# A change to a kernel

A Trainium2 kernel in raw Bass. Each change is traced through the code before it is run; then its result is given, and at the end why.

## The inputs

From the reference program:

~~~python
D_MODEL = 1024
BATCH = 1
SEQ = 256
DEPTH = 1
DEC_BATCH = 8
DEC_SEQ = 1
PAST_LEN = 1024
PAGE_SIZE = 128
CONV_WIDTH = D_MODEL // 4
CONV_K = 3
ATTN_HEAD_DIM = 64
ATTN_HEADS = (D_MODEL - CONV_WIDTH) // ATTN_HEAD_DIM
ATTN_WIDTH = ATTN_HEADS * ATTN_HEAD_DIM
D_MIX = CONV_WIDTH + ATTN_WIDTH
D_IN_PROJ = 3 * CONV_WIDTH + 3 * ATTN_WIDTH
DILATED_PATTERNS = ((128, 1), (512, 4), (2048, 16))
WINDOW_MAX = max(w for w, _ in DILATED_PATTERNS)
ATTN_SCALE = 1.0 / math.sqrt(ATTN_HEAD_DIM)
N_BUCKETS = 32
MAX_DISTANCE = WINDOW_MAX
MEM_TOKENS = 256
MEM_HEADS = 4
MEM_HEAD_DIM = D_MODEL // MEM_HEADS
MEM_WIDTH = MEM_HEADS * MEM_HEAD_DIM
MEM_SCALE = 1.0 / math.sqrt(MEM_HEAD_DIM)
N_EXPERTS = 32
TOP_K = 4
D_FF = D_MODEL
SWIGLU_LIMIT = 7.0
SWIGLU_ALPHA = 1.702
EXPERT_BLOCK = 128
LN_EPS = 1e-5
DEEPNORM_ALPHA = (2 * DEPTH) ** 0.25
DEEPNORM_BETA = (8 * DEPTH) ** -0.25
NEG_INF = -1e30
kernel_name = 'hymba_conv_dilated_attn_moe_decoder_step'
~~~

The reference program's inputs, by name, type and shape:

~~~text
x_prompt: float32 [1, 256, 1024]
x_sample: float32 [8, 1, 1024]
mem_prompt: float32 [1, 256, 1024]
cache_win_k: float32 [1, 8, 1024, 12, 64]
cache_win_v: float32 [1, 8, 1024, 12, 64]
state_conv: float32 [1, 8, 2, 256]
cache_mem_k: float32 [1, 8, 256, 4, 256]
cache_mem_v: float32 [1, 8, 256, 4, 256]
rel_bias_table: float32 [32, 12]
w_in: float32 [1, 1024, 3072]
w_conv: float32 [1, 3, 256]
w_out: float32 [1, 1024, 1024]
ln1_g: float32 [1, 1024]
ln1_b: float32 [1, 1024]
w_mem_q: float32 [1, 1024, 1024]
w_mem_k: float32 [1, 1024, 1024]
w_mem_v: float32 [1, 1024, 1024]
w_mem_o: float32 [1, 1024, 1024]
ln2_g: float32 [1, 1024]
ln2_b: float32 [1, 1024]
w_router: float32 [1, 1024, 32]
b_router: float32 [1, 32]
w_gate_up: float32 [1, 32, 1024, 2048]
b_gate_up: float32 [1, 32, 2048]
w_down: float32 [1, 32, 1024, 1024]
b_down: float32 [1, 32, 1024]
ln3_g: float32 [1, 1024]
ln3_b: float32 [1, 1024]
~~~

## The kernel

This version passes the check below. Parts that the changes do not touch are left out, as marked.

~~~python
import math
from contextlib import ExitStack
import numpy as np
import concourse.bass as bass
from concourse import mybir
F32 = mybir.dt.float32
BF16 = mybir.dt.bfloat16
F32R = mybir.dt.float32r
I32 = mybir.dt.int32
ALU = mybir.AluOpType
ACT = mybir.ActivationFunctionType
AX = mybir.AxisListType
P = 128
D = 1024
DC = D // P
NP_ = 256
NS = 8
T = NP_ + NS
TCH = [(0, P), (P, P), (2 * P, NS)]
CW = 256
H = 12
E = 64
AW = H * E
HP = H // 2
NPROJ = 3 * CW + 3 * AW
MH = 4
MT = 256
NX = 32
TOPK = 4
SLOTS = 64
EPS = 1e-5
ALPHA = 2 ** 0.25
PAST = 1024
# ... lines 34 to 39 stand in the diff
MEM_PAIRS = (2, 0, 3, 1)
BY_DVE = (4, 0, 1, 2, 3)
BY_POOL = (5, 6, 7)
BY_ACT = (5, 6)
GB0, GC0, HH0, Q0, K0, V0 = 0, 2, 4, 6, 12, 18
def reach(d):
    return sum(1 for w, s in PATTERNS if 0 <= d <= w and d % s == 0)
def bucket(d):
    half = 16
    if d < half:
        return d
    f = np.log(np.float32(d) / np.float32(half)) / np.float32(math.log(2048 / half)) * np.float32(half)
    return min(half + int(f), 31)
def sample_positions():
    pos = [p for p in range(PAST) if reach(PAST - p)]
    return pos
def constants():
    parts = {}
    parts["ident"] = np.eye(P)
    parts["before"] = np.triu(np.ones((P, P)), 1)
    parts["iota"] = np.tile(np.arange(1, SLOTS + 1), (P, 2))
    own = np.zeros((P, NS * H))
    for b in range(NS):
        own[b, b * H:(b + 1) * H] = 1
    parts["own"] = own
# ... lines 65 to 89 left out
    return s
STREAM = stream()
AT = {key: n for n, key in enumerate(STREAM)}
NPRE = len(STREAM)
FILL = {1: 0, 2: 1, 4: 2, 5: 3, 7: 4, 8: 5, 10: 6, 11: 7}
PER_EXPERT = 12
ESLOTS = 16
ROUND = 4 * PER_EXPERT
def decoder_layer(nc, x_prompt, x_sample, mem_prompt, cache_win_k, cache_win_v, state_conv, cache_mem_k,
                  cache_mem_v, rel_bias_table, w_in, w_conv, w_out, ln1_g, ln1_b, w_mem_q, w_mem_k, w_mem_v,
                  w_mem_o, ln2_g, ln2_b, w_router, b_router, w_gate_up, b_gate_up, w_down, b_down, ln3_g,
                  ln3_b, const, y_prompt, y_sample, o_wk, o_wv, o_conv, o_mk, o_mv, o_sk, o_sv, o_sconv):
    ctx = ExitStack()
    with ctx:
        def sem(name):
            return ctx.enter_context(nc.semaphore(name))
        ring = ctx.enter_context(nc.sbuf_tensor("ring", [P, RING, 2048], F32))
        LATE = 2 * AW + H * 256 + 2 * D + 2 * 512 + 2 * 512
        ARENA = 28590 - LATE
        arena = ctx.enter_context(nc.sbuf_tensor("arena", [P, ARENA], F32))
        with ExitStack() as early:
            x_split = early.enter_context(nc.sbuf_tensor("x_split", [P, 2, DC, T], F32R))
            w_split = early.enter_context(nc.sbuf_tensor("w_split", [P, 2, 2, 1024], F32R))
        assert 2 * DC * T + 4 * 1024 <= LATE
        late = ctx.enter_context(nc.sbuf_tensor("late", [P, LATE], F32))
# ... lines 115 to 121 stand in the diff
        top = [0]
        def region(n):
            a = top[0]
            top[0] += n
            return a
        def view(a, *dims):
            n = int(np.prod(dims))
            v = arena[:, a:a + n] if a < ARENA else late[:, a - ARENA:a - ARENA + n]
            if len(dims) == 2:
                return v.rearrange("p (a b) -> p a b", a=dims[0])
            if len(dims) == 3:
                return v.rearrange("p (a b c) -> p a b c", a=dims[0], b=dims[1])
            return v
        a_const = region(NCONST)
        cst = view(a_const, NCONST)
        def con(name):
            a, n = CONST_AT[name]
            return cst[:, a:a + n]
        ident = con("ident")
        a_small = region(700)
        small = view(a_small, 700)
        cut = [0]
        def tiny(n):
            a = cut[0]
            cut[0] += n
            assert cut[0] <= 700
            return small[:, a:a + n]
        a_xT = region(DC * T)
        xT = view(a_xT, DC, T)
        a_xh = region(3 * D)
        xh = view(a_xh, 3, D)
        a_bgu = region(2 * D)
        bgu = view(a_bgu, 2 * D)
# ... lines 155 to 164 left out
        memkT = view(a_memT, DC, MT)
        memk_nat = view(a_xh, 2, D)
        qs_nat = view(a_xh + 2 * D, D)
        a_ss = region(200)
        ssc = view(a_ss, 200)
        assert top[0] <= ARENA, (top[0], ARENA)
        top[0] = ARENA
        a_vnat = region(2 * AW)
        vnat = view(a_vnat, 2, AW)
        a_bias = region(H * 256)
        bias = view(a_bias, H, 256)
        a_memv = region(2 * D)
        memv = view(a_memv, 2, D)
        a_lg = region(2 * 512)
        lg = view(a_lg, 2, 512)
        a_pt = region(2 * 512)
        pt = view(a_pt, 2, 512)
        assert top[0] == ARENA + LATE
        x_hi, x_lo = ([x_split[:, i, c, :] for c in range(DC)] for i in range(2))
        w_hi, w_lo = ([w_split[:, b, i, :] for b in range(2)] for i in range(2))
        b_row = view(a_xh + D, 384)
        es = view(a_bias, 264)
        pts = view(a_bias + 264, 2, 128)
        selfw = view(a_bias + 264 + 256, 128)
        avs = view(a_bias + 264 + 384, 2, D)
# ... lines 190 to 198 stand in the diff
        mv = tiny(6).rearrange("p (t n) -> p t n", t=3)
        rstd = tiny(6).rearrange("p (t n) -> p t n", t=3)
        tab = tiny(H)
        tab8 = tiny(NS * H)
        bsm = tiny(2 * H).rearrange("p (c h) -> p c h", c=2)
        brc = tiny(1)
        bself = tiny(1)
        warm = tiny(2)
        sself = tiny(1)
        dself = tiny(H)
        a_low = a_small + cut[0]
        tiny(P)
        beforeb, onesb = (arena[:, a_low + 64 * i:a_low + 64 * i + 64].bitcast(BF16) for i in range(2))
        m0 = a_proj
        xTe = view(m0, DC, P)
        g2 = view(m0 + 1024, 512)
        u2 = view(m0 + 1536, 512)
        sg_ = view(m0 + 2048, 512)
        act_ = view(m0 + 2560, 512)
        actT = view(m0 + 3072, 4, P)
        yb = view(m0 + 3584, 2, 512)
        wr = view(m0 + 4608, DC, NX)
        g3 = view(m0 + 4864, 2, D)
        m1 = m0 + 4864 + 2 * D
        assert m1 + 768 + 2 * T + 2 * SLOTS <= a_mix + DC * T
# ... lines 224 to 235 left out
        extra = [view(a, 2048) for a in (a_memT, a_memv, a_lg, a_bias + D)]
        yo = view(a_bias, 3, D)
# ... lines 238 to 242 left out
        s_par = sem("s_par")
# ... lines 244 to 263 left out
        s_bt = sem("s_bt")
        s_bt_out = sem("s_bt_out")
        s_bscr = sem("s_bscr")
        s_bias = sem("s_bias")
# ... lines 268 to 368 left out
        def reader_done(eng, n):
# ... lines 370 to 376 left out
            elif what in GROUP0:
                if i % 2 == 0:
                    eng.wait_ge(s_half, GROUP0[what] + i // 2 + 1 - GROUP0["wmv"])
                else:
                    per = 2 if what in ("wmv", "wmk") else 4
                    eng.wait_ge(s_dn, TILE0[what] + per * (i // 2 + 1))
# ... lines 383 to 423 left out
        def _(sp):
            sp.dma_start(ident, const[:, 0:P]).then_inc(s_ident, 16)
            for j in range(2):
# ... lines 427 to 429 left out
                if j == 0:
                    sp.dma_start(xh[0:NS, 2, :], x_sample.rearrange("b s d -> (b s) d")).then_inc(s_ident, 16)
            sp.dma_start(cst[:, P:NCONST], const[:, P:NCONST]).then_inc(s_const, 16)
            sp.dma_start(tab[0:NX, :], rel_bias_table).then_inc(s_const, 16)
            sp.dma_start(xh[0:2 * NS, 0, 0:CW], state_conv[0].rearrange("b k c -> (b k) c")).then_inc(s_const, 16)
            for n, (what, i) in enumerate(STREAM):
# ... lines 436 to 459 left out
            def item_load(e0, m):
                e, i = e0 + m // PER_EXPERT, m % PER_EXPERT
                dst, done = expert_slot(m), expert_landed(m)
                if i < 8:
                    src = gate_rows[bass.ds(e, 1), i * P:(i + 1) * P, :].rearrange("a p n -> (a p) n")
                    sp.dma_start(dst, src).then_inc(done, 16)
                else:
                    src = down_rows[bass.ds(e, 1), (i - 8) * 2 * P:(i - 7) * 2 * P, :].rearrange(
# ... lines 468 to 502 left out
            sp.wait_ge(s_nsw, 4)
            rounds = sp.value_load(nswi[0:1, 1:2], min_val=8, max_val=40)
            with sp.If(rounds > NX // 4):
                with sp.Fori(NX // 4, rounds) as r:
                    round_loads((r % 8) * 4, (r - 1) * 4)
            yp = y_prompt[0].rearrange("(k p) n -> p k n", p=P)
            for t in (LORDER[1], LORDER[0], LORDER[2]):
                if t == LORDER[0]:
                    sp.wait_ge(s_y1, 2)
                else:
                    sp.wait_ge(s_yo, 1 if t == LORDER[1] else 2)
                if t < 2:
                    sp.dma_start(yp[:, t, :], yo[:, t, :]).then_inc(s_yst, 16)
                else:
                    sp.dma_start(y_sample.rearrange("b s d -> (b s) d"), yo[0:NS, 2, :]).then_inc(s_yst, 16)
            sp.wait_ge(s_yst, 16 * 3)
            sp.wait_ge(s_stored, 16 * 5)
            sp.wait_ge(s_kvst, 16 * 4)
            sp.wait_ge(s_mst, 16 * 2)
        @block.gpsimd
        def _(pool):
            nc.gpsimd.memset(tab[NX:NX + 1, :], 1.0).then_inc(s_zero, 1)
            pool.wait_ge(s_zero, 1)
            nc.gpsimd.memset(bgu, 0.0).then_inc(s_zero, 1)
            pool.wait_ge(s_const, 48)
# ... lines 528 to 544 stand in the diff
                dst = ring[:, n % RING, 0:2 * width].rearrange("p (b n) -> p b n", b=2)
                pool.dma_start(dst, src[2 * i:2 * i + 2].unsqueeze(0).broadcast_to((P, 2, width))).then_inc(
                    done, 16)
            def products(kq, kk, width, b):
                arrived(pool, (kq, b // 2))
                arrived(pool, (kk, b))
                q = slot((kq, b // 2))[:, (b % 2) * width:(b % 2 + 1) * width]
                k = halves((kk, b))[:, :, 0:width]
                nc.gpsimd.tensor_tensor(k, k, q.unsqueeze(1).broadcast_to((P, 2, width)), ALU.mult).then_inc(
                    s_kq, 1)
            pool.wait_ge(s_nat_out, 1)
            pool.dma_start(scratch_q, qs_nat[0:NS, 0:AW]).then_inc(s_qscr, 16)
            pool.wait_ge(s_qscr, 16)
            for b in range(NS):
                if b % 2 == 0:
                    spread("qb", scratch_q, AW, b // 2, s_spread)
                products("qb", "wk", AW, b)
            pool.wait_ge(s_nat_out, 7)
            rows = lambda o: o[0, 0].rearrange("s h e -> s (h e)").rearrange("(k p) n -> p k n", p=P)
            flat = lambda o: o[0, :, 0].rearrange("b h e -> b (h e)")
            pool.dma_start(rows(o_wv), vnat).then_inc(s_kvst, 16)
            pool.dma_start(rows(o_wk), knat).then_inc(s_kvst, 16)
            pool.dma_start(flat(o_sk), ks_nat[0:NS, :]).then_inc(s_kvst, 16)
            pool.dma_start(flat(o_sv), vs_nat[0:NS, :]).then_inc(s_kvst, 16)
            with nc.allow_non_contiguous_dma(reason="conv rows, one element per channel"):
# ... lines 570 to 577 left out
            with nc.allow_non_contiguous_dma(reason="one score per row"):
# ... lines 579 to 587 left out
            for i in MEM_PAIRS:
                spread("mqb", scratch_mq, D, i, s_mq[i])
            for b in BY_POOL:
                products("mqb", "mk", D, b)
# ... lines 592 to 594 left out
            pool.dma_start(g3[:, 0, :], ln3_g.broadcast_to((P, D))).then_inc(s_g3, 16)
            pool.dma_start(g3[:, 1, :], ln3_b.broadcast_to((P, D))).then_inc(s_g3, 16)
# ... lines 597 to 600 left out
            pool.wait_ge(s_xh, 7)
            nc.gpsimd.tensor_tensor(y1, y1, g3[:, 0, :], ALU.mult).then_inc(s_y1, 1)
            pool.wait_ge(s_y1, 1)
            nc.gpsimd.tensor_tensor(y1, y1, g3[:, 1, :], ALU.add).then_inc(s_y1, 1)
        @block.scalar
        def _(act):
            for c in range(DC):
                act.wait_ge(s_xT, c + 1)
                nc.scalar.copy(xT[:, c, :], ps[:, c % 4, 0:T]).then_inc(s_xT_out, 1)
                act.wait_ge(s_xT_out, c + 1)
                nc.scalar.copy(x_hi[c], xT[:, c, :]).then_inc(s_xhi, 1)
            def dense_out(n, dst, width, scale=1.0):
                act.wait_ge(s_dn, n + 1)
                nc.scalar.activation(dst, ps[:, n % 4, 0:width], ACT.Copy, scale=scale).then_inc(s_dn_out, 1)
            def high_part(p):
                if p >= WPIECES:
                    return
                if p % 2 == 0:
                    arrived(act, ("win", p // 2))
                if p >= 2:
                    piece_used(act, p - 2)
                nc.scalar.copy(w_hi[p % 2], win_piece(p)).then_inc(s_whi, 1)
            high_part(0)
            for g in range(6):
                for p in range(4 * g, 4 * g + 4):
# ... lines 626 to 634 stand in the diff
                parts = ((0, 256), (256, 512)) if wide_ else ((0, 128), (128, 384))
                for c, (a, z) in enumerate(parts):
                    src = ps[:, 4 + b, a:z] if wide_ else lg[:, b, a:z]
                    nc.scalar.activation(lg[:, b, a:z], src, ACT.Exp, bias=nm[:, b, c:c + 1],
                                         accum_out=sm[:, b, c:c + 1]).then_inc(s_ex, 1)
            def pt_out(h, n):
                act.wait_ge(s_pt, h + 1)
                if h >= 2:
                    act.wait_ge(s_av, h - 1)
                nc.scalar.copy(pt[:, h % 2, 0:n], ps[:, 6, 0:n]).then_inc(s_pt_out, 1)
            def av_out(h):
                act.wait_ge(s_av, h + 1)
                r = E * (h % 2)
                nc.scalar.copy(mixT[r:r + E, 2 + h // 2, 0:NP_], ps[r:r + E, 7, 0:NP_]).then_inc(s_av_out, 1)
            for step in range(H + 2):
                if step < H:
                    expo(step, False)
                if 1 <= step <= H:
                    pt_out(step - 1, 384)
                if step >= 2:
                    av_out(step - 2)
                f = FILL.get(step)
                if f is not None and f % 2 == 1:
                    g = f // 2
                    for m in range(2):
# ... lines 660 to 662 left out
            def sample_exp(k, n, own_score):
                act.wait_ge(s_snm, k + 1)
                nc.scalar.activation(es[0:n, 0:256], ps[0:n, 4, 0:256], ACT.Exp, bias=ssm[0:n, 2:3],
                                     accum_out=ssm[0:n, 3:4]).then_inc(s_sex, 1)
                if own_score:
                    nc.scalar.activation(es[0:n, 256:257], ssm[0:n, 0:1], ACT.Exp,
                                         bias=ssm[0:n, 2:3]).then_inc(s_sex, 1)
# ... lines 670 to 674 left out
            def layer_norm(k):
                for t, (_, n) in enumerate(TCH):
# ... lines 677 to 679 left out
                    nc.scalar.activation(xh[0:n, t, :], psf[0:n, 512 * ROWB[t]:512 * ROWB[t] + D], ACT.Identity,
                                         bias=mv[0:n, t, 1:2], scale=rstd[0:n, t, 1:2]).then_inc(s_xh, 1)
                for c in range(0, DC, 2):
                    act.wait_ge(s_lt, DC * k + c + 1)
                    nc.scalar.activation(xT[:, c, :], ps[:, 2 + c % 4, 0:T], ACT.Identity, bias=bcol[k][:, c:c + 1],
                                         scale=gcol[k][:, c:c + 1]).then_inc(s_lt_out, 1)
            def last_layer_norm():
                for i, t in enumerate(LORDER):
                    n = TCH[t][1]
                    act.wait_ge(s_var, 6 + i + 1)
                    nc.scalar.activation(rstd[0:n, t, 0:1], rstd[0:n, t, 0:1], ACT.Sqrt).then_inc(s_sq, 1)
                    if i == 0:
                        act.wait_ge(s_mr, 6 + 1)
                        nc.scalar.activation(yo[0:n, t, :], psf[0:n, 512 * LASTB[t]:512 * LASTB[t] + D],
                                             ACT.Identity, bias=mv[0:n, t, 1:2], scale=rstd[0:n, t, 1:2]).then_inc(
                                                 s_xh, 1)
            def key_sum(b):
                act.wait_ge(s_kq, NS + BY_POOL.index(b) + 1)
                for c in range(2):
                    for h in range(MH):
                        v = halves(("mk", b))[:, c, MT * h:MT * h + MT]
                        to = (c * NS + b) * MH + h
                        ins = nc.scalar.activation(v, v, ACT.Copy, accum_out=ssc[:, to:to + 1])
                ins.then_inc(s_ka, 1)
# ... lines 704 to 710 stand in the diff
                dense_out(n, mqT[:, n - 40, :], T, 1.0 / 16)
            for h in range(H, H + MH + 2):
                if h < H + MH:
                    expo(h, True)
                if H + 1 <= h <= H + MH:
                    pt_out(h - 1, 512)
                if h >= H + 2:
                    act.wait_ge(s_av, h - 1)
                    j = h - 2 - H
                    nc.scalar.copy(mixT[:, 2 * j:2 * j + 2, 0:NP_],
                                   ps[:, 7, :].rearrange("p (c n) -> p c n", c=2)).then_inc(s_av_out, 1)
                if h >= H + MH - 1 and h < H + MH - 1 + len(BY_ACT):
                    key_sum(BY_ACT[h - (H + MH - 1)])
            sample_exp(1, NS * MH, False)
            sample_av_out(1, D)
            nc.scalar.activation(warm[:, 1:2], con("ones")[:, 0:1], ACT.Sqrt)
            layer_norm(1)
            for t, (_, n) in enumerate(TCH):
                act.wait_ge(s_x2, t + 1)
                b = (4, 6, 2)[t]
                nc.scalar.copy(xh[0:n, t, :], psf[0:n, 512 * b:512 * b + D]).then_inc(s_x2_out, 1)
            act.wait_ge(s_rt_out, 3)
            nc.scalar.activation(rex, rex, ACT.Exp).then_inc(s_gex, 1)
            act.wait_ge(s_nsw, 4)
            act.sem_inc(e_yb, 1)
# ... lines 736 to 759 left out
        def _(dve):
            own = [0]
            def link(ins):
                own[0] += 1
                ins.then_inc(dve_own, 1)
                dve.wait_ge(dve_own, own[0])
            dve.wait_ge(s_const, 48)
            def low_parts(p0, p1):
                for p in range(p0, p1):
                    if p % 2 == 0:
                        arrived(dve, ("win", p // 2))
                    dve.wait_ge(s_whi, p + 1)
                    if p >= 2:
                        piece_used(dve, p - 2)
                    nc.vector.tensor_tensor(w_lo[p % 2], win_piece(p), w_hi[p % 2].bitcast(F32),
                                            ALU.subtract).then_inc(s_wlo, 1)
            for c in range(DC):
                dve.wait_ge(s_xhi, c + 1)
                nc.vector.tensor_tensor(x_lo[c], xT[:, c, :], x_hi[c].bitcast(F32), ALU.subtract).then_inc(s_xlo, 1)
            for c in range(DC):
                dve.wait_ge(s_mT, c + 1)
                nc.vector.tensor_copy(memT[:, c, :], ps[:, 4 + c % 4, 0:MT]).then_inc(s_mT_out, 1)
            low_parts(0, 2)
            dve.wait_ge(s_bt, 1)
            nc.vector.tensor_copy(b_row[0:H, :], ps[0:H, 4, 0:384]).then_inc(s_bt_out, 1)
# ... lines 785 to 790 stand in the diff
                nc.vector.tensor_copy(dst, psf[0:n, 512 * b:512 * b + width]).then_inc(s_nat_out, 1)
            low_parts(2, 16)
# ... lines 793 to 800 stand in the diff
            nc.vector.tensor_copy(ul, u[:, :, NP_ - 2:NP_]).then_inc(s_conv, 1)
            link(nc.vector.tensor_scalar(mixT[:, 0, :], u[:, 0, :], wc[:, 2, 0:1], None, ALU.mult))
            low_parts(18, 19)
            link(nc.vector.tensor_scalar(mixT[:, 1, :], u[:, 1, :], wc[:, 2, 1:2], None, ALU.mult))
            for tap, back in ((1, 1), (0, 2)):
                for c in range(2):
                    o = mixT[:, c, back:NP_]
                    link(nc.vector.scalar_tensor_tensor(o, u[:, c, 0:NP_ - back], wc[:, tap, c:c + 1], o,
                                                        ALU.mult, ALU.add))
                    o = mixT[:, c, NP_:T]
                    st = stT[:, c, :].rearrange("p (b k) -> p k b", k=2)[:, tap, :]
                    link(nc.vector.scalar_tensor_tensor(o, st, wc[:, tap, c:c + 1], o, ALU.mult, ALU.add))
                low_parts(20 - tap, 21 - tap)
            link(nc.vector.tensor_tensor(mixT[:, 0:2, :], mixT[:, 0:2, :], proj[:, GB0:GB0 + 2, :], ALU.mult))
            low_parts(21, WPIECES)
            nc.vector.tensor_copy(beforeb, con("before")).then_inc(s_low, 1)
            nc.vector.tensor_copy(onesb, con("ones")).then_inc(s_low, 1)
            rows_out(1, vnat[:, 0, :], P, AW)
            rows_out(2, vnat[:, 1, :], P, AW)
            rows_out(3, vs_nat[0:NS, :], NS, AW)
            rows_out(4, knat[:, 0, :], P, AW)
            rows_out(5, knat[:, 1, :], P, AW)
            rows_out(6, ks_nat[0:NS, :], NS, AW)
            dve.wait_ge(s_nat_out, 7)
            dve.wait_ge(s_qscr, 16)
            q_s = qs_nat[0:NS, 0:AW]
            link(nc.vector.tensor_tensor(q_s, q_s, ks_nat[0:NS, :], ALU.mult))
            nc.vector.tensor_reduce(dself[0:NS, :], q_s.rearrange("p (h e) -> p h e", h=H), AX.X, ALU.add).then_inc(
                s_selfd, 1)
            def head_max(h):
# ... lines 831 to 837 stand in the diff
                    nc.vector.tensor_tensor_reduce(lg[:, b, a:z], ps[:, 4 + b, a:z], bias[:, h, w:256], 1.0, -3e38,
                                                   ALU.add, ALU.max, mx[:, b, c:c + 1]).then_inc(dve_own, 1)
                    own[0] += 1
                dve.wait_ge(dve_own, own[0])
                nc.vector.tensor_scalar(nm[:, b, :], mx[:, b, :], -1.0, None, ALU.mult).then_inc(s_nm, 1)
            def head_norm(h, parts):
                b = h % 2
                dve.wait_ge(s_ex, 2 * h + 2)
                link(nc.vector.reciprocal(rs[:, b, :], sm[:, b, :]))
                for c, (a, z) in enumerate(parts):
                    ins = nc.vector.tensor_scalar(lg[:, b, a:z], lg[:, b, a:z], rs[:, b, c:c + 1], None, ALU.mult)
                    ins.then_inc(s_pn, 1)
            def key_sums(kk, width, heads, b, n_products, done):
                dve.wait_ge(s_kq, n_products)
                n = width // heads
                src = halves((kk, b))[:, :, 0:width].rearrange("p c (h e) -> p c h e", e=n)
                dst = ssc[:, 0:2 * NS * heads].rearrange("p (c b h) -> p c b h", c=2, b=NS)[:, :, b, :]
                nc.vector.tensor_reduce(dst, src, AX.X, ALU.add).then_inc(done, 1)
            def key_scores(b):
                arrived(dve, ("mqb", b // 2))
                arrived(dve, ("mk", b))
                for c in range(2):
                    for h in range(MH):
                        k = halves(("mk", b))[:, c, MT * h:MT * h + MT]
                        q = slot(("mqb", b // 2))[:, (b % 2) * D + MT * h:(b % 2) * D + MT * h + MT]
# ... lines 863 to 940 left out
            def layer_norm(k):
# ... lines 942 to 945 left out
                for c in range(1, DC, 2):
                    dve.wait_ge(s_lt, DC * k + c + 1)
                    nc.vector.tensor_scalar(xT[:, c, :], ps[:, 2 + c % 4, 0:T], gcol[k][:, c:c + 1],
                                            bcol[k][:, c:c + 1], ALU.mult, ALU.add).then_inc(s_lt_odd, 1)
            def last_layer_norm():
                dve.wait_ge(s_g3, 32)
                for i, t in enumerate(LORDER):
                    n = TCH[t][1]
                    stats_of(2, i, t, LASTB[t])
                    if i:
                        nc.vector.scalar_tensor_tensor(
                            yo[0:n, t, :], psf[0:n, 512 * LASTB[t]:512 * LASTB[t] + D], mv[0:n, t, 0:1],
# ... lines 958 to 965 left out
            for c in range(2):
                nc.vector.tensor_tensor(sc4[:, c], sc4[:, c], bsm[:, c, :].unsqueeze(1).broadcast_to((P, NS, H)),
# ... lines 968 to 972 left out
            rows_out(7, qs_nat[0:NS, :], NS, D)
# ... lines 974 to 990 left out
            for b in BY_POOL:
                if b not in BY_ACT:
                    key_sums("mk", D, MH, b, NS + BY_POOL.index(b) + 1, s_kr2)
# ... lines 994 to 1018 left out
            wide = lambda v: v.broadcast_to((P, 3, NX))
# ... lines 1020 to 1037 left out
            nc.vector.scalar_tensor_tensor(posm[0:NS, 2:3, :], ps[0:NS, 1, 192:224].unsqueeze(1), 1.0,
# ... lines 1039 to 1041 left out
            iota4 = con("iota").rearrange("p (a s) -> p a s", a=2).unsqueeze(1).broadcast_to(four)
            def select(q):
                nc.vector.tensor_tensor(Sel, iota4, posm[:, :, bass.ds(q, 2)].unsqueeze(3).broadcast_to(four),
                                        ALU.is_equal).then_inc(e_sel, 1)
            def pick_biases(q):
                nc.vector.tensor_copy(selE, ident[:, bass.ds(q, 2)].unsqueeze(2).broadcast_to((P, 2, SLOTS))
                                      ).then_inc(e_sb, 1)
            def advance(q, n):
                dve.wait_ge(e_sel, n)
                nc.vector.tensor_tensor(SelG, Sel, gat[:, :, bass.ds(q, 2)].unsqueeze(3).broadcast_to(four),
                                        ALU.mult).then_inc(e_selg, 1)
                nc.vector.tensor_scalar(posm[:, :, bass.ds(q, 2)], posm[:, :, bass.ds(q, 2)], -float(SLOTS), None,
# ... lines 1054 to 1058 left out
            for i, (per, at0) in enumerate(((16.0, 16.0), (8.0, 8.0), (8.0, 7.0), (16.0, 15.0))):
                nc.vector.tensor_scalar(nswi[0:1, i:i + 1], over[0:1, :], per, at0, ALU.mult, ALU.add).then_inc(
# ... lines 1061 to 1066 left out
            nc.vector.tensor_tensor(gat, rex, wide(rsum.unsqueeze(2)), ALU.mult).then_inc(s_rt_out, 1)
# ... lines 1068 to 1116 left out
        def _(pe):
            mm = nc.tensor.matmul
            tp = nc.tensor.transpose
            pe.wait_ge(s_ident, 32)
            x2 = halves(("xp", 0))
            for c in range(DC):
                if c % 4 == 0:
                    pe.wait_ge(landed[0] if c else s_x0, 16)
                if c >= 4:
                    pe.wait_ge(s_xT_out, c - 3)
                cols = slice(P * c, P * c + P)
                tp(ps[:, c % 4, 0:P], x2[:, 0, cols], ident)
                tp(ps[:, c % 4, P:2 * P], x2[:, 1, cols], ident)
                tp(ps[:, c % 4, NP_:T], xh[0:NS, 2, cols], ident[0:NS, 0:NS]).then_inc(s_xT, 1)
            arrived(pe, ("mp", 0))
            m2_ = halves(("mp", 0))
            for c in range(DC):
                if c >= 4:
                    pe.wait_ge(s_mT_out, c - 3)
                tp(ps[:, 4 + c % 4, 0:P], m2_[:, 0, P * c:P * c + P], ident)
                tp(ps[:, 4 + c % 4, P:2 * P], m2_[:, 1, P * c:P * c + P], ident).then_inc(s_mT, 1)
            pe.wait_ge(s_mT_out, DC)
            pe.wait_ge(s_const, 48)
            pe.wait_ge(s_zero, 3)
            oh = con("oh")[0:NX + 1, :]
            tb = tab[0:NX + 1, :]
            mm(ps[0:H, 4, 0:384], tb, oh[:, 0:384], start=True, stop=True)
            for c in range(2):
# ... lines 1145 to 1152 stand in the diff
            def dense_half(what, i, tiles):
                arrived(pe, (what, i))
                w = quarters((what, i))
                count = len(tiles)
                n0 = TILE0[what] + count * (i // 2)
                for j in range(count):
                    n = n0 + j
                    if i % 2 == 0 and n >= 4:
                        pe.wait_ge(s_dn_out, n - 3)
                    out, lhs, rhs = tiles[j]
                    for k in range(4):
                        kk = 4 * (i % 2) + k
                        ins = mm(out(n), lhs(w, k, kk), rhs(w, k, kk), start=(kk == 0), stop=(kk == 7))
                    if i % 2:
                        ins.then_inc(s_dn, 1)
                if i % 2 == 0:
                    ins.then_inc(s_half, 1)
            def columns(x):
                return [(lambda n: ps[:, n % 4, 0:T],
                         lambda w, k, kk, j=j: w[:, k, P * j:P * j + P],
                         lambda w, k, kk: x[:, kk, :]) for j in range(4)]
            def token_rows(x):
                return [(lambda n: ps[:, n % 4, :],
                         lambda w, k, kk, m=m: x[:, kk, P * m:P * m + P],
                         lambda w, k, kk: w[:, k, :]) for m in range(2)]
            def win_half(i):
                for p in (2 * i, 2 * i + 1):
                    pe.wait_ge(s_wlo, p + 1)
                    for j in range(4):
                        n = 4 * (i // 2) + j
                        if p % 4 == 0 and n >= 4:
                            pe.wait_ge(s_dn_out, n - 3)
                        for k in range(2):
                            kk = 2 * (p % 4) + k
                            cols = slice(512 * k + P * j, 512 * k + P * j + P)
                            terms = ((w_hi, x_hi), (w_hi, x_lo), (w_lo, x_hi))
                            for m, (w, x) in enumerate(terms):
                                ins = mm(ps[:, n % 4, 0:T], w[p % 2][:, cols], x[kk],
                                         start=(kk == 0 and m == 0), stop=(kk == 7 and m == 2))
                        if p % 4 == 3:
                            ins.then_inc(s_dn, 1)
                    if p % 4 < 3:
                        ins.then_inc(s_wused, 1)
            pe.wait_ge(s_xlo, DC)
            for i in range(6):
                win_half(i)
            def turn(k, src, col, n, chunks):
                b = (4, 4, 6, 4, 6, 4, 6)[k] if k < 7 else 4
                if k in (3, 4, 5, 6):
                    pe.wait_ge(s_nat_out, k - 1)
                for c in range(chunks):
                    ins = tp(psf[0:n, 512 * b + P * c:512 * b + P * c + P], src[:, c, col:col + n], ident)
                ins.then_inc(s_nat, 1)
            for i in range(6, 12):
# ... lines 1207 to 1213 stand in the diff
            for k, (src, t) in enumerate([(V0, 0), (V0, 1), (V0, 2), (K0, 0), (K0, 1), (K0, 2)]):
                turn(k + 1, proj[:, src:src + HP, :], TCH[t][0], TCH[t][1], HP)
            def scores(h):
                r, c, b = E * (h % 2), h // 2, 4 + h % 2
                if h >= 2:
                    pe.wait_ge(s_nm, h - 1)
                q = proj[r:r + E, Q0 + c, :]
                k = proj[r:r + E, K0 + c, :]
                mm(ps[:, b, 0:P], q[:, 0:P], k[:, 0:P], start=True, stop=True)
                mm(ps[:, b, P:3 * P], q[:, P:2 * P], k[:, 0:2 * P], start=True, stop=True).then_inc(s_sc, 1)
            def probs_turned(h):
                pe.wait_ge(s_pn, 2 * h + 2)
                if h >= 1:
                    pe.wait_ge(s_pt_out, h)
                for j in range(3):
                    ins = tp(ps[:, 6, P * j:P * j + P], lg[:, h % 2, P * j:P * j + P], ident)
                ins.then_inc(s_pt, 1)
            def values(h):
                pe.wait_ge(s_pt_out, h + 1)
                if h >= 1:
                    pe.wait_ge(s_av_out, h)
                r = E * (h % 2)
                v = vnat[:, :, E * h:E * h + E]
                mm(ps[r:r + E, 7, 0:P], v[:, 0, :], pt[:, h % 2, 0:P], start=True, stop=True)
                mm(ps[r:r + E, 7, P:NP_], v[:, 0, :], pt[:, h % 2, P:NP_], start=True, stop=False)
# ... lines 1239 to 1252 left out
            for c in range(DC):
# ... lines 1254 to 1257 left out
                for m in range(2):
                    ins = tp(ps[:, 4 + c % 4, P * m:P * m + P], memk_nat[:, m, P * c:P * c + P], ident)
                ins.then_inc(s_mkT, 1)
            def sample_attention(k, heads, vv, width):
# ... lines 1262 to 1270 left out
                for c in range(2):
                    ins = tp(ps[0:n, 4, P * c:P * c + P], ssc[:, n * c:n * c + n], ident)
# ... lines 1273 to 1275 left out
                for c in range(2):
                    ins = tp(ps[:, 5, n * c:n * c + n], es[0:n, P * c:P * c + P], ident[0:n, 0:n])
                if k == 0:
                    ins = mm(ps[0:NS, 6, 0:n], es[0:n, 256:257].broadcast_to((n, NS)), ident[0:n, 0:n],
# ... lines 1280 to 1300 left out
                for g in range(2):
                    pe.wait_ge(s_sav_out, 2 * k + g + 1)
                    for c in range(width // P):
                        a = 2048 + 1024 * g + P * c
                        ins = tp(psf[:, a:a + P], avs[:, g, P * c:P * c + P], ident)
# ... lines 1306 to 1308 left out
            for i in range(4):
                dense_half("wout", i, columns(mixT))
            def layer_norm(k):
                pe.wait_ge(s_dn_out, 40 if k == 0 else 56)
                for t, (t0, n) in enumerate(TCH):
                    b = ROWB[t]
                    for c in range(DC):
                        ins = tp(psf[0:n, 512 * b + P * c:512 * b + P * c + P], xT[:, c, t0:t0 + n], ident)
                    ins.then_inc(s_ln, 1)
                for t, (t0, n) in enumerate(TCH):
                    pe.wait_ge(s_xh, 3 * k + t + 1)
                    for c in range(4):
                        ins = tp(ps[:, 2 + c, t0:t0 + n], xh[0:n, t, P * c:P * c + P], ident[0:n, 0:n])
# ... lines 1322 to 1325 left out
                for c in range(4, DC):
                    pe.wait_ge(s_lt_odd if c % 2 else s_lt_out, 4 * k + (c - 4) // 2 + 1)
                    for t, (t0, n) in enumerate(TCH):
                        ins = tp(ps[:, 2 + c % 4, t0:t0 + n], xh[0:n, t, P * c:P * c + P], ident[0:n, 0:n])
# ... lines 1330 to 1333 left out
            for i in range(4):
                dense_half("wmq", i, columns(xT))
            pe.wait_ge(s_dn_out, 48)
            turn(7, mqT, NP_, NS, DC)
            for h in range(H, H + MH + 2):
# ... lines 1339 to 1349 left out
                if 1 <= j <= MH:
                    pe.wait_ge(s_pn, 2 * h)
                    pe.wait_ge(s_pt_out, h - 1)
                    for qc in range(2):
                        for mc in range(2):
                            ins = tp(ps[:, 6, MT * mc + P * qc:MT * mc + P * qc + P],
                                     lg[:, (h - 1) % 2, MT * qc + P * mc:MT * qc + P * mc + P], ident)
# ... lines 1357 to 1366 left out
            sample_attention(1, MH, "mv", D)
            pe.wait_ge(s_sat_out, 2 * H + 2 * DC)
            for i in range(4):
                dense_half("wmo", i, columns(mixT))
# ... lines 1371 to 1375 left out
            def x2_rows(t):
                (t0, n), b = TCH[t], (4, 6, 2)[t]
                for c in range(DC):
                    ins = tp(psf[0:n, 512 * b + P * c:512 * b + P * c + P], xT[:, c, t0:t0 + n], ident)
# ... lines 1380 to 1382 left out
            for t, (t0, n) in enumerate(TCH):
                ins = tp(ps[0:n, 1, NX * t:NX * t + NX], lgTs[0:NX, t0:t0 + n], ident[0:NX, 0:NX])
# ... lines 1385 to 1390 left out
            for t, (t0, n) in enumerate(TCH):
# ... lines 1392 to 1399 left out
            def gather():
                for c in range(DC):
                    for t, (_, n) in enumerate(TCH):
                        ins = mm(ps[:, 6 + c // 4, P * (c % 4):P * (c % 4) + P], xh[0:n, t, P * c:P * c + P],
# ... lines 1404 to 1409 left out
            for t, (t0, n) in enumerate(TCH):
                ins = tp(ps[0:NX, 3, t0:t0 + n], gat[0:n, t, :], ident[0:n, 0:n])
            ins.then_inc(s_rt, 1)
            pe.wait_ge(s_nsw, 4)
            def gate_up(r, k):
                a = k % 2
                for c in range(-1, 8):
# ... lines 1417 to 1421 left out
                    for gu in range(2):
                        for j in range(2):
                            ins = mm(ps[64 * j:64 * j + 64, gu, :], x,
                                     w[:, D * gu + 512 * j:D * gu + 512 * j + 512], start=(c < 0), stop=(c == 7),
# ... lines 1426 to 1429 left out
            def turn_act():
                for q in range(4):
                    ins = tp(ps[:, 2, P * q:P * q + P], act_[:, P * q:P * q + P], ident)
# ... lines 1433 to 1457 left out
            def sum_turned(t, half):
                t0, n = TCH[t]
                for c in range(4 * half, 4 * half + 4):
                    a = 512 * LASTB[t] + P * c
                    mm(psf[0:n, a:a + P], xT[:, c, t0:t0 + n], ident, start=(c % 4 == 0), stop=False,
                       skip_group_check=True)
            def pair(r, j, last=False):
# ... lines 1465 to 1479 left out
                for t, (t0, n) in enumerate(TCH):
                    ins = tp(ps[:, 3, t0:t0 + n], SelG[0:n, t].rearrange("p a s -> p (a s)"), ident[0:n, 0:n])
# ... lines 1482 to 1519 left out
_INS = ["x_prompt", "x_sample", "mem_prompt", "cache_win_k", "cache_win_v", "state_conv", "cache_mem_k",
        "cache_mem_v", "rel_bias_table", "w_in", "w_conv", "w_out", "ln1_g", "ln1_b", "w_mem_q", "w_mem_k",
        "w_mem_v", "w_mem_o", "ln2_g", "ln2_b", "w_router", "b_router", "w_gate_up", "b_gate_up", "w_down",
        "b_down", "ln3_g", "ln3_b"]
_OUTS = [(1, NP_, D), (NS, 1, D), (1, 1, NP_, H, E), (1, 1, NP_, H, E), (1, 1, 2, CW), (1, 1, MT, MH, D // MH),
         (1, 1, MT, MH, D // MH), (1, NS, 1, H, E), (1, NS, 1, H, E), (1, NS, 2, CW)]
def kernel(**inputs):
# ... lines 1527 to 1532 left out
    for name in _INS:
        a = _np.ascontiguousarray(inputs[name])
        arrays[f"in_{name}_dram"] = a
        args.append(nc.dram_tensor(f"in_{name}_dram", a.shape, _mybir.dt.from_np(a.dtype), kind="ExternalInput").ap())
    arrays["shape_constants"] = CONST
    args.append(nc.dram_tensor("shape_constants", CONST.shape, _mybir.dt.float32, kind="ExternalInput").ap())
    for i, shape in enumerate(_OUTS):
        args.append(nc.dram_tensor(f"out_{i}_dram", shape, _mybir.dt.float32, kind="ExternalOutput").ap())
# ... lines 1541 to 1543 left out
~~~

## The check

Each version is built for the chip and then run in the instruction-level simulator with its race detector on. The run must end, and the outputs must be finite and agree with the reference within bounds. A version can fail by a data race, a semaphore race, a deadlock, NaN or inf, wrong values, a read of memory that it has not written, or a refusal by the build. The simulator fills memory that was never written with NaN and refuses most reads of bytes that still belong to an earlier tile.

## Change 1, to the kernel above

~~~diff
--- before.py
+++ after.py
@@ -34,6 +34,7 @@
 PATTERNS = ((128, 1), (512, 4), (2048, 16))
 NEG = -1e30
 RING = 12
+SHIFTS = 16
 ROWB = (4, 6, 0)
 LASTB = (6, 2, 0)
 LORDER = (1, 0, 2)
@@ -115,7 +116,7 @@
         nswi = ctx.enter_context(nc.sbuf_tensor("nswi", [1, 4], I32))
         ps = ctx.enter_context(nc.psum_tensor("ps", [P, 8, 512], F32))
         psf = ps[:, :, :].rearrange("p b n -> p (b n)")
-        scratch_bias = nc.dram_tensor("scratch_bias", [H, P, 384], F32, kind="Internal").ap()
+        scratch_bias = nc.dram_tensor("scratch_bias", [H, SHIFTS, 384], F32, kind="Internal").ap()
         scratch_q = nc.dram_tensor("scratch_q", [NS, AW], F32, kind="Internal").ap()
         scratch_mq = nc.dram_tensor("scratch_mq", [NS, D], F32, kind="Internal").ap()
         scratch_self = nc.dram_tensor("scratch_self", [NS, H], F32, kind="Internal").ap()
@@ -190,9 +191,10 @@
         stT = tiny(2 * 16).rearrange("p (c n) -> p c n", c=2)
         us = tiny(2 * NS).rearrange("p (c b) -> p c b", c=2)
         ul = tiny(2 * 2).rearrange("p (c k) -> p c k", c=2)
-        wc = tiny(6).rearrange("p (k c) -> p k c", k=3)
-        gcol = [tiny(DC) for _ in range(2)]
-        bcol = [tiny(DC) for _ in range(2)]
+        par = tiny(6 + 4 * DC)
+        wc = par[:, 0:6].rearrange("p (k c) -> p k c", k=3)
+        gcol, bcol = ([par[:, 6 + DC * (2 * i + j):6 + DC * (2 * i + j) + DC] for i in range(2)] for j in range(2))
+        par_rows = view(a_xh + D + 384, P)
         mx, nm, sm, rs = (tiny(4).rearrange("p (a b) -> p a b", a=2) for _ in range(4))
         ssm = tiny(8)
         stats = tiny(36).rearrange("p (t n) -> p t n", t=3)
@@ -528,17 +530,17 @@
             pool.wait_ge(s_zero, 2)
             nc.gpsimd.tensor_copy(tab8[0:NX + 1, :].rearrange("p (b h) -> p b h", b=NS),
                                   tab[0:NX + 1, :].unsqueeze(1).broadcast_to((NX + 1, NS, H))).then_inc(s_zero, 1)
-            with nc.allow_non_contiguous_dma(reason="columns of small parameters"):
-                for k in range(3):
-                    pool.dma_start(wc[:, k, :], w_conv[0, k].rearrange("(c p) -> p c", p=P)).then_inc(s_par, 16)
-                for g, b, gc, bc in ((ln1_g, ln1_b, gcol[0], bcol[0]), (ln2_g, ln2_b, gcol[1], bcol[1])):
-                    pool.dma_start(gc, g[0].rearrange("(c p) -> p c", p=P)).then_inc(s_par, 16)
-                    pool.dma_start(bc, b[0].rearrange("(c p) -> p c", p=P)).then_inc(s_par, 16)
+            pool.dma_start(par_rows[0:6, :], w_conv[0].rearrange("k (c p) -> (k c) p", p=P)).then_inc(s_par, 16)
+            for i, v in enumerate((ln1_g, ln1_b, ln2_g, ln2_b)):
+                pool.dma_start(par_rows[6 + DC * i:6 + DC * i + DC, :], v[0].rearrange("(c p) -> c p", p=P)).then_inc(
+                    s_par, 16)
+            with nc.allow_non_contiguous_dma(reason="one router bias per row"):
                 pool.dma_start(brc[0:NX, :], b_router[0].rearrange("(e a) -> e a", a=1)).then_inc(s_par, 16)
             pool.dma_start(bgu[0:NX, :], b_gate_up[0]).then_inc(s_bgu, 16)
             pool.dma_start(o_sconv[0, :, 0, :], state_conv[0, :, 1, :]).then_inc(s_stored, 16)
             pool.wait_ge(s_bt_out, 1)
-            pool.dma_start(scratch_bias, b_row[0:H, :].unsqueeze(1).broadcast_to((H, P, 384))).then_inc(s_bscr, 16)
+            pool.dma_start(scratch_bias, b_row[0:H, :].unsqueeze(1).broadcast_to((H, SHIFTS, 384))).then_inc(
+                s_bscr, 16)
             def spread(kind, src, width, i, done):
                 n = AT[(kind, i)]
                 reader_done(pool, n - RING)
@@ -626,9 +628,13 @@
                     high_part(p + 1)
                 for n in range(4 * g, 4 * g + 4):
                     dense_out(n, proj[:, n, :], T, 0.125 if Q0 <= n < K0 else 1.0)
-            act.wait_ge(s_bscr, 16)
-            act.dma_start(bias, bass.AP(scratch_bias.tensor, P - 1, [[383, P], [P * 384, H], [1, 256]])).then_inc(
-                s_bias, 16)
+                if g == 3:
+                    act.wait_ge(s_bscr, 16)
+                if g >= 3:
+                    for j in ((0, 1, 2), (3, 4, 5), (6, 7))[g - 3]:
+                        diagonals = bass.AP(scratch_bias.tensor, P - 1 - SHIFTS * j,
+                                            [[383, SHIFTS], [SHIFTS * 384, H], [1, 256]])
+                        act.dma_start(bias[SHIFTS * j:SHIFTS * j + SHIFTS], diagonals).then_inc(s_bias, 16)
             def expo(h, wide_):
                 act.wait_ge(s_nm, h + 1)
                 b = h % 2
@@ -704,7 +710,7 @@
             sample_exp(0, NS * H, True)
             sample_av_out(0, AW)
             nc.scalar.activation(warm[:, 0:1], con("ones")[:, 0:1], ACT.Sqrt)
-            act.wait_ge(s_par, 16 * 8)
+            act.wait_ge(s_bt_out, 5)
             act.wait_ge(s_mst, 32)
             layer_norm(0)
             for n in range(40, 48):
@@ -785,6 +791,7 @@
             nc.vector.tensor_copy(bsm, ps[:, 5, 0:2 * H].rearrange("p (c h) -> p c h", c=2)).then_inc(s_bt_out, 1)
             nc.vector.tensor_copy(bself[0:NS * H, :], ps[0:NS * H, 5, 32:33]).then_inc(s_bt_out, 1)
             nc.vector.tensor_copy(stT, ps[:, 6, 0:32].rearrange("p (c n) -> p c n", c=2)).then_inc(s_bt_out, 1)
+            nc.vector.tensor_copy(par, ps[:, 6, 32:32 + 6 + 4 * DC]).then_inc(s_bt_out, 1)
             def rows_out(k, dst, n, width):
                 b = (4, 4, 6, 4, 6, 4, 6)[k] if k < 7 else 4
                 dve.wait_ge(s_nat, k + 1)
@@ -793,8 +800,8 @@
             rows_out(0, qs_nat[0:NS, 0:AW], NS, AW)
             low_parts(16, 18)
             dve.wait_ge(s_dn_out, 6)
-            dve.wait_ge(s_par, 16 * 8)
-            dve.wait_ge(s_bt_out, 4)
+            dve.wait_ge(s_par, 16 * 6)
+            dve.wait_ge(s_bt_out, 5)
             u = proj[:, GC0:GC0 + 2, :]
             link(nc.vector.tensor_tensor(u, u, proj[:, HH0:HH0 + 2, :], ALU.mult))
             nc.vector.tensor_copy(us, u[:, :, NP_:T]).then_inc(s_conv, 1)
@@ -831,7 +838,7 @@
                 b = h % 2
                 dve.wait_ge(s_sc, h + 1)
                 if h == 0:
-                    dve.wait_ge(s_bias, 16)
+                    dve.wait_ge(s_bias, 16 * (P // SHIFTS))
                 if h >= 2:
                     dve.wait_ge(s_pt, h - 1)
                 for c, (a, z, w) in enumerate(((0, 128, 128), (128, 384, 0))):
@@ -1145,8 +1152,10 @@
                 mm(ps[:, 5, c * H:(c + 1) * H], oh[:, 384 + c * P:384 + (c + 1) * P], tb, start=True, stop=True)
             mm(ps[0:NS * H, 5, 32:33], tab8[0:NX + 1, :], oh[:, 640:641], start=True, stop=True)
             for c in range(2):
-                ins = tp(ps[:, 6, 16 * c:16 * c + 16], xh[0:2 * NS, 0, P * c:P * c + P], ident[0:2 * NS, 0:2 * NS])
-            ins.then_inc(s_bt, 1)
+                tp(ps[:, 6, 16 * c:16 * c + 16], xh[0:2 * NS, 0, P * c:P * c + P], ident[0:2 * NS, 0:2 * NS])
+            pe.wait_ge(s_par, 16 * 6)
+            n_par = 6 + 4 * DC
+            tp(ps[:, 6, 32:32 + n_par], par_rows[0:n_par, :], ident[0:n_par, 0:n_par]).then_inc(s_bt, 1)
             def stay_awake(n, out):
                 for _ in range(n):
                     mm(out, ident, ident, start=True, stop=True)
@@ -1207,7 +1216,7 @@
                 win_half(i)
                 if i == 6:
                     pe.wait_ge(s_dn_out, 12)
-                    pe.wait_ge(s_bt_out, 4)
+                    pe.wait_ge(s_bt_out, 5)
                     turn(0, proj[:, Q0:K0, :], NP_, NS, HP)
             pe.wait_ge(s_dn_out, 24)
             pe.wait_ge(s_nat_out, 1)
~~~

### Trace

1. Hunks in order.
- `SHIFTS = 16` is added.
- `scratch_bias` shrinks from `[H, P, 384]` to `[H, SHIFTS, 384]` in DRAM.
- `wc`, `gcol`, `bcol` become slices of one `par = tiny(38)`. `par_rows` is a 128-wide view at `a_xh + D + 384`.
- Pool: seven parameter DMAs become five row DMAs plus `brc`, so `s_par` ends at 96. The `scratch_bias` write carries 16 copies.
- ACT: one bias DMA after all six groups becomes eight DMAs issued at g = 3, 4, 5.
- ACT: the `s_par` wait becomes `s_bt_out` 5.
- DVE: a copy of `par` from bank 6, columns 32:70, makes a fifth `s_bt_out`.
- DVE: the conv waits become 96 and 5, and `head_max(0)` waits `s_bias` 128.
- PE: a third transpose into bank 6 after `s_par` 96, carrying `s_bt`. The wait before `turn(0)` becomes 5.

2. Space for `par`. Before: 6 + 2·8 + 2·8 = 38 columns. After: 6 + 4·8 = 38. The small region is unchanged.

3. Does `par` keep its meaning? `w_conv` rows are (k c), so row 2k+c holds w[k, 128c+p], and `par[:, 0:6]` viewed "(k c)" gives `wc[:, k, c]`. Vector rows start at 6, 14, 22, 30 for ln1_g, ln1_b, ln2_g, ln2_b. `gcol` takes j = 0: 6 and 22. `bcol` takes j = 1: 14 and 30. These match.

4. Who writes `par_rows`? Five DMAs fill partitions 0:38, 128 columns each: 6 + 4·8 = 38 rows. `tp(ps[:, 6, 32:32 + n_par], par_rows[0:n_par, :], ident[0:n_par, 0:n_par])` reads exactly those, after `pe.wait_ge(s_par, 16 * 6)`. Six DMAs of 16 give 96, so the wait needs every one complete. The view covers xh offsets 1408..1536; `b_row` covers 1024..1408, the state rows 0..256, and the sample rows begin at 2048. There is no overlap.

5. Bank 6: columns 0:32 and 32:70 are disjoint, and the instruction carrying `s_bt` is the last transpose. The Trainium skill (TensorE page) states that matmuls complete in program order, so `s_bt` covers the earlier ones. The DVE copy precedes its fifth `s_bt_out`, and `pe.wait_ge(s_bt_out, 5)` stands before `turn(0)`; `turn(2)`, which reuses bank 6, comes later on PE. This closes.

6. Can the new PE wait deadlock? Pool's parameter DMAs stand behind `s_const` 48 and `s_zero`, both met by SP and Pool itself. Pool's `pool.wait_ge(s_bt_out, 1)` stands after the DMAs are issued. PE then gives `s_bt`, DVE gives `s_bt_out`, Pool writes `scratch_bias`, and ACT's `s_bscr` at g = 3 is met. The printed lines form no cycle.

7. Diagonal addresses. For piece j, partition q: 127 − 16j + 383q = 384q + (127 − (16j+q)). With p = 16j+q this is row q, column 127 − p. j = 0, q = 0: columns 127..382. j = 3, q = 5: p = 53, columns 74..329. j = 7, q = 15: columns 0..255. The head stride 16·384 matches the new tensor. All 16 rows are equal copies, so the values are those of before, in bounds. Eight DMAs times 16 is 128 = `16 * (P // SHIFTS)`, the full total.

8. Where does `bias` live, and what else is there when the DMAs go out early? `late` is allocated after the `early` stack closed, so it takes the bytes of `x_split` and `w_split`; `assert 2 * DC * T + 4 * 1024 <= LATE` says as much. In floats from the start of `late`: `x_split` has 2·8·264 = 4224, at 0..4224. `w_split` has 4096, at 4224..8320. `a_vnat` is 0..1536 (2·768). `a_bias` is 1536..4608 (12·256). So `bias` covers the last part of `x_hi` (2112 floats: the end of chunk 5 and chunks 6, 7), all of `x_lo`, and 384 floats of `w_hi[0]`.

9. Who still reads those bytes at g = 3? ACT's loop at g = 3 runs `dense_out(12..15)`, whose last wait is `s_dn` ≥ 16. PE's `win_half(i)` forms n = 4·(i//2)+j. i = 0, 1 form tiles 0..3; i = 6, 7 form tiles 12..15; i = 8, 9 form 16..19; i = 10, 11 form 20..23. Each runs `mm(ps[:, n % 4, 0:T], w[p % 2][:, cols], x[kk], ...)` with `terms` naming `x_hi` and `x_lo` for kk = 0..7. So `s_dn` = 16 says only that halves 0..7 are done; halves 8..11 still read every chunk of both.

10. Does something hold the DMA until then? The ACT lines are `if g == 3: act.wait_ge(s_bscr, 16)`, then `act.dma_start(bias[...])` for j = 0, 1, 2. `s_bscr` says only that Pool's DRAM write landed. Partitions 0..47 of offsets 1536..4608 are written while PE is in group 4. At g = 4 (`s_dn` ≥ 20) partitions 48..95 follow, with halves 10, 11 outstanding. At g = 5 (`s_dn` ≥ 24) all readers are done, so pieces 6 and 7 are safe. The old single DMA stood behind `dense_out(23)` and was safe for the same reason.

11. Could the writes be ordered after the reads by PE's later waits? PE's tile 20 needs `s_dn_out` 17, which comes from ACT's `dense_out(16)`, issued after the g = 3 DMAs, but nothing waits for their completion there; `s_bias` is waited on only in `head_max(0)`, on DVE. So PE reads of groups 4 and 5 and the DMA writes are unordered. Also `w_hi[0]`, columns 0..384, is rewritten by ACT's `high_part` for pieces 16, 18, 20, 22 while the DMA writes its first 384 floats on the same partitions. Issue order on ACT does not order a DMA's landing against a later ACT copy. That is a second race.

12. Remaining waits: ACT's `s_bt_out` 5 before `layer_norm(0)` covers `gcol` and `bcol`, written by DVE's fifth copy. `brc` is inside the DVE wait for `s_par` 96; its reader is left out.

13. Weighing: the layout arithmetic, parameter transpose and counts close. The early bias DMAs overwrite `x_lo`, part of `x_hi` and part of `w_hi[0]` with no order against PE's reads in groups 4 and 5, on every schedule. The race detector should meet this before any output is compared; wrong projections (Q/K/V tiles 16..23) would be the consequence if it did not. Forecast: a data race in SBUF.

Verdict before the run: it fails with a data race (chance of passing: 4 in 100).

### Result

The version failed with a data race.

~~~text
RaceCondition: Single-core race (core 0)
WRITE(late) without proper synchronization with prior op READ(x_split) which is PE instruction #451, but this WRITE is only synchronized with PE instructions through #437. The current op is SDMA packets on HWDGE queue of Activation (qActDynamicHW) engines 0,1,2,3,4,5,6,7,8,9,10,11,12,13,14,15 (#0 on engine 0).
Prior Instruction I-3078 :  PE Matmult out=[dt.float32@ps_set+1024:[[4096, 128], [1, 264]]] in=[dt.float32r@x_split_set+2112:[[4224, 128], [1, 264]], dt.float32r@w_split_set+256:[[4096, 128], [1, 128]]] start_tensor_calc=False stop_tensor_calc=False tile_size=(128, 128) tile_position=(0, 0) 
Current Instruction I-1372 : ACT DMACopy wait:S[s_bscr]>=16 out=[dt.float32@late_set+1536:[[8704, 16], [256, 12], [1, 256]]] in=[dt.float32@scratch_bias_set+127:[[383, 16], [6144, 12], [1, 256]]] queue=qActDynamicHW mode=Copy oob_is_err=True cce_op=AluOpType.bypass single_packet=False ant_dge_precooked=True  update:S[s_bias]+=16
~~~

## Trying a fix

Steps 9 and 10 found this fault. The write at `late`+1536 with source offset 127 is piece j = 0; the read at `x_split`+2112 is `x_lo[0]`, in bank 2. Issuing every piece at g = 5, after `dense_out(23)`, also removes step 11's `w_hi[0]` race.

~~~diff
--- before.py
+++ after.py
@@ -629,8 +629,7 @@
                 for n in range(4 * g, 4 * g + 4):
                     dense_out(n, proj[:, n, :], T, 0.125 if Q0 <= n < K0 else 1.0)
-                if g == 3:
+                if g == 5:
                     act.wait_ge(s_bscr, 16)
-                if g >= 3:
-                    for j in ((0, 1, 2), (3, 4, 5), (6, 7))[g - 3]:
+                    for j in range(P // SHIFTS):
                         diagonals = bass.AP(scratch_bias.tensor, P - 1 - SHIFTS * j,
                                             [[383, SHIFTS], [SHIFTS * 384, H], [1, 256]])
~~~

At g = 5 `dense_out(23)` has waited for `s_dn` 24, so PE has finished every read of `x_split` and `w_split`, and `high_part` has no piece left. Eight DMAs still bring `s_bias` to 128, on disjoint partitions. No space or count changes. The remaining risk is a fault hidden behind the first, likely only in left-out users of `par` or the `xh` bytes; the printed waits on these close. Chance of passing: 92 in 100.

The patched version passed the check.

The run confirms that the race is gone and that the outputs agree; the patched version was not run on a chip. The patch cures the fault: each piece covers `x_lo`, so none may start before `s_dn` 24. It gives up the overlap of pieces 0 to 5 with groups 4 and 5, and keeps the smaller scratch and the row loads. The forecast's "`high_part` has no piece left" rests on `WPIECES`, set in a left-out line. The forecast's "in bank 2" is wrong of the read: `x_lo[0]` lies in SBUF, and it is the output of the matmul that reads it which lies in PSUM bank 2.

## Why change 1 failed

The deciding rule is that the readers of reused bytes must have finished before the new tensor is written on those bytes; it comes from the code and the message. Before the change, the single DMA stood behind `dense_out(23)`, whose wait for `s_dn` 24 is met by the last matmul of the last input projection tile. A chip could be harmed too, depending on timing: the bytes are really shared, and nothing holds the early DMAs until PE has read them.

The trace in hindsight. The forecast before the first run was right, by the real cause. Steps 8 to 10 decided it: the byte map, the `s_dn` count of 16, and halves 8..11 still reading.

Step 11's "rewritten by ACT's `high_part` for pieces 16, 18, 20, 22 while the DMA writes" is loose in the order: `high_part(16)` is issued at p = 15, before the g = 3 DMAs, so only 18, 20 and 22 are later copies; but no wait here orders the copy of piece 16 before the DMAs either.

Step 13 is false in "Q/K/V tiles 16..23": with K0 = 12 and V0 = 18, tiles 16 and 17 are K and 18..23 are V; Q is 6..11. No run showed that these values would be wrong.

The second race of step 11, against `w_hi[0]`, was not reported by itself; in the patched version the DMAs wait for `s_dn` 24, and PE can give that only after it has used what those copies wrote. Its pass also bears out the parameter transpose and the counts; step 12's `brc` reader rests on left-out lines.

To carry over. When a DMA into a buffer that reuses freed SBUF bytes is moved earlier, map the bytes of both tensors and check that the waits in front of it cover the last reads and writes of the old one on the bytes that the DMA writes, not just the DMA's source data.
